# A change to a kernel

A Trainium2 kernel in Tile for eight cores. Each change is traced through the code before it is run; then its result is given, and at the end why.

## The inputs

From the reference program:

~~~python
D_MODEL = 1024
BATCH = 1
SEQ = 512
DEPTH = 2
N_MIXERS = 2
N_NSA_LAYERS = (DEPTH + N_MIXERS - 1) // N_MIXERS
N_DIFF_LAYERS = DEPTH // N_MIXERS
REL_BUCKETS = 32
REL_MAX_DIST = 128
N_BIAS_MAPS = 16
NSA_HEADS = 16
NSA_GROUPS = 4
NSA_HPG = NSA_HEADS // NSA_GROUPS
NSA_HEAD_DIM = D_MODEL // NSA_HEADS
NSA_WIDTH = NSA_HEADS * NSA_HEAD_DIM
NSA_KV = NSA_GROUPS * NSA_HEAD_DIM
CMP_BLOCK = 32
CMP_STRIDE = 16
CMP_HIDDEN = 2 * NSA_HEAD_DIM
SEL_BLOCK = 64
SEL_TOPK = 8
WINDOW = 512
NSA_QBLOCK = 64
NSA_SPLIT_SIZES = [NSA_WIDTH] + [NSA_KV] * 6 + [3 * NSA_HEADS, NSA_WIDTH]
NSA_IN = sum(NSA_SPLIT_SIZES)
DIFF_HEADS = 8
DIFF_HALF = D_MODEL // (2 * DIFF_HEADS)
DIFF_VDIM = 2 * DIFF_HALF
DIFF_WIDTH = DIFF_HEADS * DIFF_VDIM
DIFF_IN = 4 * DIFF_WIDTH
DIFF_QBLOCK = 128
NEG = -1e30
BIG = 1e9
EPS = 1e-6
kernel_name = "hybrid_nsa_diffattn_sandwich"
_drawn_inputs = setup_float32
def setup_float32(seed: int = 0) -> dict:
    key = jax.random.key(0)
    ks = jax.random.split(key, 20)
    nrm = jax.random.normal
    f32 = jnp.float32
    A, Bn = N_NSA_LAYERS, N_DIFF_LAYERS
    ld = CMP_BLOCK * NSA_HEAD_DIM
    return {
        "x": nrm(ks[0], (BATCH, SEQ, D_MODEL), f32),
        "rel_bias_table": 0.3 * nrm(ks[1], (REL_BUCKETS, N_BIAS_MAPS), f32),
        "norm_pre": 1.0 + 0.05 * nrm(ks[2], (DEPTH, D_MODEL), f32),
        "norm_post": 1.0 + 0.05 * nrm(ks[3], (DEPTH, D_MODEL), f32),
        "nsa_w_in": nrm(ks[4], (A, D_MODEL, NSA_IN), f32) * D_MODEL ** -0.5,
        "nsa_cmp_pe_k": 0.5 * nrm(ks[5], (A, CMP_BLOCK, NSA_HEAD_DIM), f32),
        "nsa_cmp_w1_k": nrm(ks[6], (A, ld, CMP_HIDDEN), f32) * ld ** -0.5,
        "nsa_cmp_w2_k": nrm(ks[7], (A, CMP_HIDDEN, NSA_HEAD_DIM), f32) * CMP_HIDDEN ** -0.5,
        "nsa_cmp_pe_v": 0.5 * nrm(ks[8], (A, CMP_BLOCK, NSA_HEAD_DIM), f32),
        "nsa_cmp_w1_v": nrm(ks[9], (A, ld, CMP_HIDDEN), f32) * ld ** -0.5,
        "nsa_cmp_w2_v": nrm(ks[10], (A, CMP_HIDDEN, NSA_HEAD_DIM), f32) * CMP_HIDDEN ** -0.5,
        "nsa_w_out": nrm(ks[11], (A, NSA_WIDTH, D_MODEL), f32) * NSA_WIDTH ** -0.5,
        "diff_w_in": nrm(ks[12], (Bn, D_MODEL, DIFF_IN), f32) * D_MODEL ** -0.5,
        "diff_lambda_q1": 0.1 * nrm(ks[13], (Bn, DIFF_HALF), f32),
        "diff_lambda_k1": 0.1 * nrm(ks[14], (Bn, DIFF_HALF), f32),
        "diff_lambda_q2": 0.1 * nrm(ks[15], (Bn, DIFF_HALF), f32),
        "diff_lambda_k2": 0.1 * nrm(ks[16], (Bn, DIFF_HALF), f32),
        "diff_subln": 1.0 + 0.05 * nrm(ks[17], (Bn, DIFF_WIDTH), f32),
        "diff_w_out": nrm(ks[18], (Bn, DIFF_WIDTH, D_MODEL), f32) * DIFF_WIDTH ** -0.5,
    }
def setup_float32(seed=0):
    import zlib
    import numpy as np
    out = dict(_drawn_inputs(seed))
    spreads = {}
    factors = {'diff_lambda_k1': 2.86, 'diff_lambda_k2': 3.076}
    for name, (base, spread) in spreads.items():
        noise = np.random.default_rng([zlib.crc32(name.encode()), seed]).standard_normal(out[name].shape)
        drawn = base * np.exp(spread * noise) if base else spread * noise
        out[name] = __import__('jax').numpy.asarray(drawn.astype(out[name].dtype))
    for name, factor in factors.items():
        out[name] = (out[name] * factor).astype(out[name].dtype)
    return out
def setup_inputs():
    return {k: jnp.asarray(v).astype(jnp.bfloat16) for k, v in setup_float32(0).items()}
~~~

## The kernel

This version passes the check below.

~~~python
import math
import numpy as np
import ml_dtypes
from concourse import mybir
import concourse.bass as bass
BF = mybir.dt.bfloat16
F32 = mybir.dt.float32
AF = mybir.ActivationFunctionType
OP = mybir.AluOpType
AX = mybir.AxisListType
RG = [list(range(8))]
MESH = ("core_a", "core_b", "hbm")
EPS = 1e-6
NEG = -1e30
LAMBDA_INIT = 0.8 - 0.6 * math.exp(-0.3)
NJ = 1040
J0 = 32
WX = 872
XNEAR = 225
def input_shard_spec():
    return {"rel_bias_table": (None, MESH)}
def _rel_bucket(n):
    n = np.maximum(n, 0)
    nf = np.maximum(n, 1).astype(np.float32)
    large = 16 + (np.log(nf / np.float32(16)) / np.float32(math.log(8.0)) * np.float32(16)).astype(np.int32)
    return np.where(n < 16, n, np.minimum(large, 31))
def _consts():
    dist = 512 - np.arange(NJ)
    onehot = np.zeros((33, NJ), np.float32)
    for j, d in enumerate(dist):
        onehot[32 if d < 0 else int(_rel_bucket(np.array(d))), j] = 1.0
    rev = np.zeros((128, 2, 128), np.float32)
    for p in range(128):
        for hh in range(2):
            rev[p, hh, 127 - (hh * 64 + p % 64)] = 1.0
    ident = np.eye(128, dtype=np.float32)
    m = np.arange(128)
    quad = (m[:, None] % 32 == m[None, :] % 32).astype(np.float32)
    blk = np.zeros((128, 4), np.float32)
    for p in range(128):
        if p % 32 != 31:
            blk[p, p // 32] = 1.0
    anyc = np.ones((128, 1), np.float32)
    anyc[:31, 0] = 0.0
    onehot[31, :] -= 1.0
    f = np.concatenate([quad, blk, anyc], axis=1)
    b = np.concatenate([rev.reshape(128, 256), ident], axis=1).astype(ml_dtypes.bfloat16)
    return onehot.astype(ml_dtypes.bfloat16), b, f
def kernel(tc, ins, outs):
    nc = tc.nc
    V, A, G, PE = nc.vector, nc.scalar, nc.gpsimd, nc.tensor
    onehot_np, cb_np, cf_np = _consts()
    onehot_d = nc.inline_tensor(onehot_np, name="c_onehot")
    cb_d = nc.inline_tensor(cb_np, name="c_bf")
    cf_d = nc.inline_tensor(cf_np, name="c_f32")
    rv_d = nc.dram_tensor("rv_scratch", [2, NJ], BF)
    x = ins["x"][0]
    w_in = ins["nsa_w_in"][0].rearrange("(k p) c -> p k c", p=128)
    dw_in = ins["diff_w_in"][0].rearrange("(k p) c -> p k c", p=128)
    with tc.sbuf_pool(name="sb", bufs=1) as sb, \
         tc.psum_pool(name="p_s", bufs=4) as p_s, \
         tc.psum_pool(name="p_m", bufs=2) as p_m, \
         tc.psum_pool(name="p_o", bufs=2) as p_o, \
         tc.manual_schedule(engines={mybir.EngineType.PE}):
        def T(shape, dt, name):
            return sb.tile(shape, dt, name=name)
        def MM(shape, name, dt=F32):
            return p_m.tile(shape, dt, name=name, tag="mm")
        def SS(shape, name, dt=F32):
            return p_s.tile(shape, dt, name=name, tag="ss")
        def OO(shape, name):
            return p_o.tile(shape, F32, name=name, tag="oo")
        warm = T([128, 512], BF, "warm")
        V.memset(warm[:], 0.0)
        ones = T([128, 128], BF, "ones")
        V.memset(ones[:], 1.0)
        mhalf = T([128, 4], F32, "mhalf")
        V.memset(mhalf[:], -0.5)
        tab = T([33, 2], BF, "tab")
        V.memset(tab[32:33, :], NEG)
        Vn = T([128, 4, 128], BF, "Vn")
        V2 = T([128, 4, 128], BF, "V2")
        hs = T([128, 2, 32], F32, "hs")
        V.memset(hs[:], 0.0)
        Pc = T([128, 2, 4, 32], BF, "Pc")
        V.memset(Pc[:], 0.0)
        gp8 = T([8, 128], BF, "gp8")
        oneh = T([33, NJ], BF, "oneh")
        cb = T([128, 384], BF, "cb")
        cf = T([128, 133], F32, "cf")
        xn = T([128, 4, 1024], BF, "xn")
        W1 = T([128, 8, 646], BF, "W1")
        A.dma_start(out=tab[0:32, :], in_=ins["rel_bias_table"][:, :])
        A.dma_start(out=oneh[:], in_=onehot_d[:, :])
        A.dma_start(out=gp8[:], in_=ins["norm_pre"][0].rearrange("(k p) -> k p", p=128))
        nc.sync.dma_start(out=cb[:], in_=cb_d[:, :])
        for t in range(4):
            nc.sync.dma_start(out=xn[:, t, :], in_=x[128 * t:128 * t + 128, :])
        pid = nc.partition_id()
        grp = pid // 2
        w_kv = w_in[:, :, 1024:2560].rearrange("p k (s c) -> p k s c", s=6)
        def load_kv(dst, first, step):
            for i in range(2):
                nc.sync.dma_start(out=W1[:, :, dst + 64 * i:dst + 64 * i + 64], in_=w_kv[:, :, first + i * step, bass.ds(grp * 64, 64)])
        nc.sync.dma_start(out=W1[:, :, 0:128], in_=w_in[:, :, bass.ds(pid * 128, 128)])
        load_kv(256, 2, 2)
        load_kv(384, 3, 2)
        nc.sync.dma_start(out=W1[:, :, 512:640], in_=w_in[:, :, bass.ds(pid * 128 + 2608, 128)])
        nc.sync.dma_start(out=W1[:, :, 640:646], in_=w_in[:, :, bass.ds(pid * 6 + 2560, 6)])
        load_kv(128, 0, 1)
        rev = cb[:, 0:256].rearrange("p (a b) -> p a b", a=2)
        ident = cb[:, 256:384]
        quad = cf[:, 0:128]
        blk = cf[:, 128:132]
        anyc = cf[:, 132:133]
        def heat(n, tile, width):
            for _ in range(n):
                PE.matmul(tile[:, 0:width], lhsT=warm[:, 0:128], rhs=warm[:, 0:width], start=True, stop=True, skip_group_check=True)
        pb = [MM([128, 512], "pb0"), MM([128, 512], "pb1"), OO([128, 512], "pb2")]
        heat(4, pb[0], 512)
        rv = T([2, NJ], BF, "rv")
        WT = T([128, 2, WX], BF, "WT")
        for i, (a, b) in enumerate(((0, 512), (512, 1024), (1024, NJ))):
            PE.matmul(pb[i][0:2, 0:b - a], lhsT=tab[:, :], rhs=oneh[:, a:b], start=True, stop=True, skip_group_check=True)
            if i == 1:
                A.activation(rv[:, a:b], pb[i][0:2, 0:b - a], AF.Copy)
            else:
                V.tensor_copy(rv[:, a:b], pb[i][0:2, 0:b - a])
        G.dma_start(out=rv_d[:, :], in_=rv[:])
        def rsqrt_mean(src, width, name, n=1):
            v = T([128, n], F32, name + "_v")
            r = T([128, n], F32, name + "_r")
            V.tensor_scalar(v[:], src, 1.0 / width, EPS, op0=OP.mult, op1=OP.add)
            G.tensor_tensor(r[:], v[:], mhalf[:, 0:n], op=OP.pow)
            return r
        pgp = p_o.tile([128, 8], BF, name="pgp", tag="oo")
        PE.transpose(pgp[:], gp8[:], ident[0:8, 0:8])
        gpf = T([128, 8], F32, "gpf")
        V.tensor_copy(gpf[:], pgp[:])
        xg = T([128, 8, 512], BF, "xg")
        xj = T([128, 1024], BF, "xj")
        sx = T([128, 4], F32, "sx")
        rn = T([128, 4], F32, "rn")
        rh = T([128, 4], F32, "rh")
        rq = T([128, 4], F32, "rq")
        rhi = T([128, 4], BF, "rhi")
        rlo = T([128, 4], F32, "rlo")
        dg = T([128, 2, 4, 128], BF, "dg")
        for v in range(2):
            tx = [SS([128, 4, 256], "tx", BF) for i in range(2)]
            for tt in range(2):
                t = 2 * v + tt
                A.activation(xj[:], xn[:, t, :], AF.Square, accum_out=sx[:, t:t + 1])
                for k in range(8):
                    PE.transpose(tx[k // 4][:, k % 4, 128 * tt:128 * tt + 128], xn[:, t, 128 * k:128 * k + 128], ident)
            c = slice(2 * v, 2 * v + 2)
            r_ = rsqrt_mean(sx[:, c], 1024, "rn%d" % v, 2)
            for k in range(8):
                if v == 1 and k in (2, 5, 7):
                    A.activation(xg[:, k, 256 * v:256 * v + 256], tx[k // 4][:, k % 4, :], AF.Copy, scale=gpf[:, k:k + 1])
                else:
                    V.tensor_scalar(xg[:, k, 256 * v:256 * v + 256], tx[k // 4][:, k % 4, :], gpf[:, k:k + 1], None, op0=OP.mult)
            if v == 0:
                for h in range(2):
                    base = rv_d[h:h + 1, J0:J0 + 1]
                    src = bass.AP(tensor=base.tensor, offset=base.offset, ap=[[1, 64], [64, 2], [1, WX]])
                    G.dma_start(out=WT[64 * h:64 * h + 64, :, :], in_=src)
            V.tensor_copy(rhi[:, c], r_[:])
            V.tensor_tensor(rlo[:, c], r_[:], rhi[:, c], op=OP.subtract)
            for t in range(2 * v, 2 * v + 2):
                V.tensor_scalar(dg[:, 0, t, :], ident, r_[:, t - 2 * v:t - 2 * v + 1], None, op0=OP.mult)
                A.activation(dg[:, 1, t, :], ident, AF.Copy, scale=rlo[:, t:t + 1])
            G.tensor_copy(rn[:, c], r_[:])
            G.tensor_scalar(rh[:, c], r_[:], 0.5, None, op0=OP.mult)
            G.tensor_scalar(rq[:, c], r_[:], 0.25, None, op0=OP.mult)
        C1 = T([128, 32, 128], BF, "C1")
        G.tensor_copy(C1[:, 0, 0:1], rn[:, 3:4])
        for i, s in enumerate("kv"):
            nc.sync.dma_start(out=C1[64 * i:64 * i + 64, :, :],
                              in_=ins["nsa_cmp_w1_" + s][0].rearrange("(j d) h -> d j h", d=64))
        nc.sync.dma_start(out=cf[:], in_=cf_d[:, :])
        pe = T([32, 128], BF, "pe")
        W2k = T([128, 2, 64], BF, "W2k")
        W2v = T([128, 64], BF, "W2v")
        for i, s in enumerate("kv"):
            nc.sync.dma_start(out=pe[:, 64 * i:64 * i + 64], in_=ins["nsa_cmp_pe_" + s][0])
        for i in range(2):
            nc.sync.dma_start(out=W2k[:, i, :], in_=ins["nsa_cmp_w2_k"][0])
        nc.sync.dma_start(out=W2v[:], in_=ins["nsa_cmp_w2_v"][0])
        WO = T([128, 8, 1024], BF, "WO")
        wo_r = ins["nsa_w_out"][0].rearrange("(k p) c -> p k c", p=128)
        for i in range(4):
            nc.sync.dma_start(out=WO[:, 2 * i:2 * i + 2, :], in_=wo_r[:, 2 * i:2 * i + 2, :])
        xres = T([128, 2, 256], BF, "xres")
        gpost = T([128, 2, 256], BF, "gpost")
        gpre2 = T([128, 256], BF, "gpre2")
        for q in range(4):
            sl = slice(32 * q, 32 * q + 32)
            cs = slice(256 * q, 256 * q + 256)
            nc.sync.dma_start(out=xres[sl, :, :], in_=x.rearrange("(v t) c -> t v c", v=2)[bass.ds(pid * 32, 32), :, cs])
            nc.sync.dma_start(out=gpost[sl, :, :], in_=ins["norm_post"][:, cs].unsqueeze(0).to_broadcast([32, 2, 256]))
            nc.sync.dma_start(out=gpre2[sl, :], in_=ins["norm_pre"][1, cs].unsqueeze(0).to_broadcast([32, 256]))
        D1 = T([128, 8, 4, 128], BF, "D1")
        def load_d1(i):
            nc.sync.dma_start(out=D1[:, :, i, :], in_=dw_in[:, :, bass.ds(pid * 128 + 1024 * i, 128)])
        load_d1(0)
        load_d1(1)
        lamv = T([128, 4, 64], BF, "lamv")
        for i, n in enumerate(("q1", "k1", "q2", "k2")):
            nc.sync.dma_start(out=lamv[:, i, :], in_=ins["diff_lambda_" + n][0:1, :].to_broadcast([128, 64]))
        sub = T([128, 128], BF, "sub")
        nc.sync.dma_start(out=sub[:], in_=ins["diff_subln"][0:1, bass.ds(pid * 128, 128)].to_broadcast([128, 128]))
        WO2 = T([128, 8, 1024], BF, "WO2")
        wo2_r = ins["diff_w_out"][0].rearrange("(k p) c -> p k c", p=128)
        qT = T([128, 512], BF, "qT")
        KA = T([128, 512], BF, "KA")
        KB = T([128, 512], BF, "KB")
        kvc = T([128, 544], BF, "kvc")
        rb = T([128, 512], F32, "rb")
        def proj1(p_, c0, v):
            for k in range(8):
                PE.matmul(p_[:, 256 * v:256 * v + 256], lhsT=W1[:, k, c0:c0 + 128], rhs=xg[:, k, 256 * v:256 * v + 256],
                          start=(k == 0), stop=(k == 7), skip_group_check=True)
        pq_ = MM([128, 512], "pq")
        heat(2, pq_, 512)
        proj1(pq_, 0, 0)
        proj1(pq_, 0, 1)
        pk_ = MM([128, 512], "pk")
        proj1(pk_, 256, 0)
        prb = OO([128, 512], "prb")
        for v in range(2):
            c = slice(256 * v, 256 * v + 256)
            for i in range(2):
                PE.matmul(prb[:, c], lhsT=ones[:], rhs=dg[:, i, 2 * v:2 * v + 2].rearrange("p a b -> p (a b)"),
                          start=(i == 0), stop=(i == 1), skip_group_check=True)
            A.activation(rb[:, c], prb[:, c], AF.Copy)
        proj1(pk_, 256, 1)
        V.scalar_tensor_tensor(qT[:], pq_[:], 0.125, rb[:], op0=OP.mult, op1=OP.mult)
        V.tensor_tensor(KA[:], pk_[:], rb[:], op=OP.mult)
        V.tensor_copy(KB[0:64, :], KA[64:128, :])
        A.activation(KB[64:128, :], KA[0:64, :], AF.Copy)
        pkv_ = MM([128, 512], "pkv")
        heat(4, pkv_, 512)
        class Att:
            def __init__(self, q, kk, t, name):
                self.t, self.name = t, name
                n = 128 * (t + 1)
                S = [SS([128, 512], "S") for h in range(2)]
                for h in range(2):
                    PE.matmul(S[h][:, 0:n], lhsT=q[64 * h:64 * h + 64, 128 * t:128 * t + 128],
                              rhs=kk[h][64 * h:64 * h + 64, 0:n], start=True, stop=False)
                a = max(0, n - 256)
                x0 = XNEAR + (128 if t == 0 else 0)
                for hh in range(2):
                    for h in range(2):
                        PE.matmul(S[h][:, a:n], lhsT=rev[64 * h:64 * h + 64, hh, :],
                                  rhs=WT[64 * h:64 * h + 64, hh, x0:x0 + n - a], start=False, stop=(hh == 1))
                self.P = T([128, 2, n], BF, "P" + name)
                self.l = T([128, 2], F32, "l" + name)
                for h in range(2):
                    nm = T([128, 1], F32, "nm%s%d" % (name, h))
                    V.tensor_reduce(nm[:], S[h][:, 0:n], axis=AX.X, op=OP.max, negate=True)
                    A.activation(self.P[:, h, :], S[h][:, 0:n], AF.Exp, bias=nm[:, 0:1], accum_out=self.l[:, h:h + 1])
            def transpose(self, num):
                t, name = self.t, self.name
                co = T([128, 2], F32, "co" + name)
                V.reciprocal(co[:], self.l[:])
                V.tensor_tensor(co[:], co[:], num, op=OP.mult)
                m = 2 * (t + 1)
                tp = MM([128, m, 128], "tp", BF)
                self.PT = T([128, m, 128], BF, "PT" + name)
                for h in range(2):
                    V.tensor_scalar(self.P[:, h, :], self.P[:, h, :], co[:, h:h + 1], None, op0=OP.mult)
                    for i in range(t + 1):
                        PE.transpose(tp[:, h * (t + 1) + i, :], self.P[:, h, 128 * i:128 * i + 128], ident)
                if t < 2:
                    A.activation(self.PT[:], tp[:], AF.Copy)
                else:
                    V.tensor_copy(self.PT[:, 0:t + 1, :], tp[:, 0:t + 1, :])
                    A.activation(self.PT[:, t + 1:m, :], tp[:, t + 1:m, :], AF.Copy)
            def values(self, out, vt):
                t = self.t
                for h in range(2):
                    for kt in range(t + 1):
                        PE.matmul(out(h), lhsT=self.PT[:, h * (t + 1) + kt, :], rhs=vt(kt), start=False, stop=False, skip_group_check=True)
        def open_o(name):
            O = OO([128, 2, 128], name)
            PE.matmul(O[:].rearrange("p a b -> p (a b)"), lhsT=warm[:, 0:128], rhs=warm[:, 0:256], start=True, stop=False, skip_group_check=True)
            return O
        kks = {1: (KA, KB), 2: (KB, KA)}
        att = {}
        O1 = {}
        def S1(b, t):
            att[b, t] = Att(qT, kks[b], t, "a%d%d" % (b, t))
        tz = T([128, 4, 134], F32, "tz")
        zs = T([128, 4, 128], F32, "zs")
        gr = T([128, 4, 6], F32, "gr")
        def natural1(t):
            p_ = MM([128, 262], "pnat")
            for k in range(8):
                PE.matmul(p_[:], lhsT=xg[:, k, 128 * t:128 * t + 128], rhs=W1[:, k, 384:646], start=(k == 0), stop=(k == 7))
            A.activation(tz[:, t, :], p_[:, 128:262], AF.Tanh, scale=rh[:, t:t + 1])
            A.activation(Vn[:, t, :], p_[:, 0:128], AF.Copy, scale=rn[:, t:t + 1])
            V.scalar_tensor_tensor(zs[:, t, :], tz[:, t, 0:128], 1.0, p_[:, 128:256], op0=OP.add, op1=OP.mult)
            G.tensor_scalar(gr[:, t, :], tz[:, t, 128:134], 1.0, rq[:, t:t + 1], op0=OP.add, op1=OP.mult)
        def tp1(b, t):
            att[b, t].transpose(gr[:, t, b:b + 4:3])
        def pv1(b, t):
            if t // 2 not in O1:
                O1[t // 2] = open_o("O1")
            att[b, t].values(lambda h: O1[t // 2][:, t % 2, 64 * h:64 * h + 64], lambda kt: Vn[:, kt, 64 * (b - 1):64 * b])
        he = T([128, 2, 32], F32, "he")
        hb = T([128, 2, 32], BF, "hb")
        kcT = T([128, 32], BF, "kcT")
        hv4 = T([128, 4, 32], BF, "hv4")
        V4 = T([128, 4, 64], BF, "V4")
        cm = T([128, 2, 4], F32, "cm")
        cl = T([128, 2, 4], F32, "cl")
        cs_ = T([128, 2, 4, 31], F32, "cs_")
        PcT = T([128, 2, 128], BF, "PcT")
        ph = {}
        def kvc_half(v):
            proj1(pkv_, 128, v)
            if v == 1:
                V.tensor_tensor(kvc[:, 0:512], pkv_[:], rb[:], op=OP.mult)
        def compress_pe():
            ppe = MM([128, 32], "ppe", BF)
            PE.transpose(ppe[:, :], pe[:, :], ident[0:32, 0:32])
            V.tensor_copy(kvc[:, 512:544], ppe[:, :])
        def compress_a(j0, j1):
            if j0 == 0:
                ph[0] = [SS([128, 33], "ph") for i in range(2)]
            for j in range(j0, j1):
                for i in range(2):
                    PE.matmul(ph[0][i][:], lhsT=C1[64 * i:64 * i + 64, j, :],
                              rhs=kvc[64 * i:64 * i + 64, j:j + 513:16], start=(j == 0), stop=(j == 31))
            if j1 == 32:
                for i in range(2):
                    V.tensor_copy(hpe[:, i, :], ph[0][i][:, 32:33])
                    V.tensor_scalar(hs[:, i, 0:31], ph[0][i][:, 0:31], hpe[:, i, :], None, op0=OP.add)
                A.activation(he[:], hs[:], AF.Tanh, scale=0.5)
                V.scalar_tensor_tensor(hb[:], he[:], 1.0, hs[:], op0=OP.add, op1=OP.mult)
        hpe = T([128, 2, 1], F32, "hpe")
        def compress_b():
            pkc = MM([128, 96], "pkc")
            PE.matmul(pkc[:, 0:32], lhsT=W2k[:].rearrange("p a b -> p (a b)"), rhs=hb[:, 0, :], start=True, stop=True, skip_group_check=True)
            V.tensor_scalar(kcT[:], pkc[:, 0:32], 0.5, None, op0=OP.mult)
            V.tensor_scalar(hv4[:], hb[:, 1:2, :].to_broadcast([128, 4, 32]), 0.5, None, op0=OP.mult)
            PE.matmul(pkc[:, 32:96], lhsT=hv4[:].rearrange("p a b -> p (a b)"), rhs=W2v[:], start=True, stop=True, skip_group_check=True)
            V.tensor_tensor(V4[:], pkc[:, 32:96].unsqueeze(1).to_broadcast([128, 4, 64]),
                            blk.unsqueeze(2).to_broadcast([128, 4, 64]), op=OP.mult)
        def compress_c():
            Sc = [SS([128, 4, 32], "Sc") for h in range(2)]
            for t in range(4):
                for h in range(2):
                    PE.matmul(Sc[h][:, t, 0:31], lhsT=qT[64 * h:64 * h + 64, 128 * t:128 * t + 128],
                              rhs=kcT[64 * h:64 * h + 64, 0:31], start=True, stop=False, skip_group_check=True)
                for hh in range(2):
                    xc = 384 - 128 * t
                    for h in range(2):
                        PE.matmul(Sc[h][:, t, 0:31], lhsT=rev[64 * h:64 * h + 64, hh, :],
                                  rhs=WT[64 * h:64 * h + 64, hh, xc:xc + 481:16],
                                  start=False, stop=(hh == 1), skip_group_check=True)
            for h in range(2):
                V.tensor_reduce(cm[:, h, :], Sc[h][:, :, 0:31], axis=AX.X, op=OP.max)
                V.tensor_tensor(cs_[:, h], Sc[h][:, :, 0:31], cm[:, h, :].unsqueeze(2).to_broadcast([128, 4, 31]), op=OP.subtract)
            A.activation(cs_[:], cs_[:], AF.Exp)
            V.tensor_reduce(cl[:], cs_[:], axis=AX.X, op=OP.add)
            V.reciprocal(cl[:], cl[:])
            V.tensor_tensor(cl[:], cl[:], gr[:].rearrange("p t (h b) -> p h t b", h=2)[:, :, :, 0], op=OP.mult)
            V.tensor_scalar(cl[:, :, 0], cl[:, :, 0], anyc, None, op0=OP.mult)
            V.tensor_tensor(Pc[:, :, :, 0:31], cs_[:], cl[:].unsqueeze(3).to_broadcast([128, 2, 4, 31]), op=OP.mult)
        def compress_d():
            ptc = MM([128, 2, 128], "ptc", BF)
            for h in range(2):
                PE.transpose(ptc[:, h, :], Pc[:, h].rearrange("p a b -> p (a b)"), ident)
            V.tensor_copy(PcT[:], ptc[:])
        og = T([128, 4, 128], BF, "og")
        def pvc(t):
            O = O1[t // 2]
            for h in range(2):
                PE.matmul(O[:, t % 2, 64 * h:64 * h + 64], lhsT=PcT[:, h, :], rhs=V4[:, t, :], start=False, stop=True, skip_group_check=True)
            V.tensor_tensor(og[:, t, :], O[:, t % 2, :], zs[:, t, :], op=OP.mult)
        def send_heads(src, hv, name):
            pt = MM([128, 2, 128], name + "_pt", BF)
            for i in range(2):
                PE.transpose(pt[:, i, :], src[:, 2 * hv + i, :], ident)
            oT = T([128, 8, 32], BF, name + "_oT")
            V.tensor_copy(oT[:].rearrange("p s f -> p (s f)"), pt[:].rearrange("p a b -> p (a b)"))
            oA = T([128, 8, 32], BF, name + "_oA")
            with tc.collective(replica_groups=RG, shared_outs=[oA[:]], sems=1, stream=name) as cc:
                (recv,) = cc.sems
                inc = cc.remote_dma_broadcast_einops(oA[:], oT[:], remote_sem=recv, rearrange="R p S f -> S p R f")
                cc.wait_inc(recv, inc, acquire=[oA[:]])
            return oA
        def allgather(dst, src, pat, name):
            with tc.collective(replica_groups=RG, shared_outs=[dst[:]], sems=1, stream=name) as cc:
                (recv,) = cc.sems
                inc = cc.remote_dma_broadcast_einops(dst[:], src[:], remote_sem=recv, repeat=pat)
                cc.wait_inc(recv, inc, acquire=[dst[:]])
        class Out:
            def __init__(self, oA, wo, layer, name):
                self.oA, self.wo, self.layer, self.name = oA, wo, layer, name
                self.y = MM([128, 256], name + "_y")
            def mm(self, r0, r1):
                for r in range(r0, r1):
                    for q in range(4):
                        PE.matmul(self.y[32 * q:32 * q + 32, :], lhsT=self.oA[:, r, :], rhs=self.wo[:, r, 256 * q:256 * q + 256],
                                  start=(r == 0), stop=(r == 7), skip_group_check=True, tile_position=(0, 32 * q))
            def squares(self):
                name = self.name
                junk = T([128, 256], BF, name + "_junk")
                self.ss = T([128, 1], F32, name + "_ss")
                A.activation(junk[:], self.y[:], AF.Square, accum_out=self.ss[:])
                self.gy = T([128, 256], F32, name + "_gy")
                V.tensor_tensor(self.gy[:], self.y[:], gpost[:, self.layer, :], op=OP.mult)
            def rstd(self):
                pr = MM([128, 1], self.name + "_p")
                PE.matmul(pr[:], lhsT=quad, rhs=self.ss[:], start=True, stop=True)
                self.r = rsqrt_mean(pr[:], 1024, self.name + "_n")
            def add(self, resid, odt):
                res = T([128, 256], odt, self.name + "_res")
                V.scalar_tensor_tensor(res[:], self.gy[:], self.r[:, 0:1], resid, op0=OP.mult, op1=OP.add)
                return res
        x1 = {}
        U = {}
        u2 = {}
        s3 = {}
        def xsq(hv):
            s3[hv] = T([128, 3], F32, "s3%d" % hv)
            jx = T([128, 256], BF, "jx%d" % hv)
            A.activation(jx[:], xres[:, hv, :], AF.Square, accum_out=s3[hv][:, 2:3])
        def cross(hv, o):
            jx = T([128, 256], BF, "jy%d" % hv)
            A.activation(jx[:], o.gy[:], AF.Square, accum_out=s3[hv][:, 0:1])
            jz = T([128, 256], F32, "jz%d" % hv)
            V.tensor_tensor_reduce(out=jz[:], in0=o.gy[:], in1=xres[:, hv, :], scale=2.0, scalar=0.0, op0=OP.mult, op1=OP.add, accum_out=s3[hv][:, 1:2])
        def second_norm(hv, o):
            name = "n2%d" % hv
            p3 = MM([128, 3], name + "_p")
            PE.matmul(p3[:], lhsT=quad, rhs=s3[hv][:], start=True, stop=True)
            p3s = T([128, 3], F32, name + "_s")
            V.tensor_copy(p3s[:], p3[:])
            w = T([128, 1], F32, name + "_w")
            r = o.r[:, 0:1]
            V.scalar_tensor_tensor(w[:], p3s[:, 0:1], r, p3s[:, 1:2], op0=OP.mult, op1=OP.add)
            V.scalar_tensor_tensor(w[:], w[:], r, p3s[:, 2:3], op0=OP.mult, op1=OP.add)
            r2 = rsqrt_mean(w[:], 1024, name)
            x1[hv] = o.add(xres[:, hv, :], F32)
            u2[hv] = T([128, 2, 128], BF, "u2%d" % hv)
            V.scalar_tensor_tensor(u2[hv][:].rearrange("p a b -> p (a b)"), x1[hv][:], r2[:, 0:1], gpre2[:], op0=OP.mult, op1=OP.mult)
        def send_u(hv):
            pt = MM([128, 2, 128], "pu2", BF)
            for j in range(2):
                PE.transpose(pt[:, j, :], u2[hv][:, j, :], ident)
            u2T = T([128, 8, 32], BF, "u2T%d" % hv)
            V.tensor_copy(u2T[:].rearrange("p (q j) t -> p j q t", q=4), pt[:].rearrange("p j (q t) -> p j q t", q=4))
            U[hv] = T([128, 8, 8, 32], BF, "U%d" % hv)
            allgather(U[hv], u2T, "R p k f -> S p k R f", "ag%d" % hv)
        q2 = T([128, 512], BF, "q2")
        k2 = T([128, 512], BF, "k2")
        tz2 = T([128, 4, 128], F32, "tz2")
        z2 = T([128, 4, 128], F32, "z2")
        subh = T([128, 128], F32, "subh")
        def proj2(hv, i):
            u, dst = U[hv], (q2, k2)[i]
            p_ = MM([128, 256], "pproj2")
            for k in range(8):
                PE.matmul(p_[:], lhsT=D1[:, k, i, :], rhs=u[:, k, :, :].rearrange("p a b -> p (a b)"), start=(k == 0), stop=(k == 7))
            A.activation(dst[:, 256 * hv:256 * hv + 256], p_[:], AF.Copy, scale=0.125 if i == 0 else 1.0)
        def natural2(t):
            u, tt = U[t // 2], t % 2
            p_ = MM([128, 256], "pnat2")
            for k in range(8):
                PE.matmul(p_[:], lhsT=u[:, k, 4 * tt:4 * tt + 4, :].rearrange("p a b -> p (a b)"), rhs=D1[:, k, 2:4, :], start=(k == 0), stop=(k == 7))
            A.activation(tz2[:, t, :], p_[:, 128:256], AF.Tanh, scale=0.5)
            V.tensor_copy(V2[:, t, :], p_[:, 0:128])
            V.scalar_tensor_tensor(z2[:, t, :], tz2[:, t, :], 1.0, p_[:, 128:256], op0=OP.add, op1=OP.mult)
            G.tensor_tensor(z2[:, t, :], z2[:, t, :], subh[:], op=OP.mult)
        lp = T([128, 2, 64], F32, "lp")
        le = T([128, 2], F32, "le")
        mapw = T([128, 2], F32, "mapw")
        def lam():
            G.tensor_scalar(subh[:], sub[:], 0.5 * (1.0 - LAMBDA_INIT), None, op0=OP.mult)
            for i in range(2):
                G.tensor_tensor(lp[:, i, :], lamv[:, 2 * i, :], lamv[:, 2 * i + 1, :], op=OP.mult)
            V.tensor_reduce(le[:], lp[:], axis=AX.X, op=OP.add)
            A.activation(le[:], le[:], AF.Exp)
            G.memset(mapw[:, 0:1], 1.0)
            V.tensor_tensor(mapw[:, 1:2], le[:, 1:2], le[:, 0:1], op=OP.subtract)
            V.tensor_scalar(mapw[:, 1:2], mapw[:, 1:2], -LAMBDA_INIT, None, op0=OP.add)
        od = T([128, 4, 128], BF, "od")
        O2 = {}
        def S2(t):
            att[3, t] = Att(q2, (k2, k2), t, "d%d" % t)
        def tp2(t):
            att[3, t].transpose(mapw[:])
        def pv2(t):
            if t // 2 not in O2:
                O2[t // 2] = open_o("O2")
            o = O2[t // 2][:, t % 2, :]
            att[3, t].values(lambda m: o, lambda kt: V2[:, kt, :])
            jd = T([128, 128], BF, "jd%d" % t)
            sd = T([128, 1], F32, "sd%d" % t)
            A.activation(jd[:], o, AF.Square, accum_out=sd[:])
            rd = rsqrt_mean(sd[:], 128, "rd%d" % t)
            V.scalar_tensor_tensor(od[:, t, :], o, rd[:, 0:1], z2[:, t, :], op0=OP.mult, op1=OP.mult)
        ov = outs[0][0].rearrange("(v r t) c -> v t r c", v=2, t=32)
        def finish(hv, o):
            fin = o.add(x1[hv][:], BF)
            FA = T([128, 8, 256], BF, "FA%d" % hv)
            allgather(FA, fin, "R p f -> S p R f", "fin%d" % hv)
            for q in range(4):
                eng = nc.scalar if hv == 1 and q % 2 else nc.sync
                eng.dma_start(out=ov[hv][:, :, 256 * q:256 * q + 256], in_=FA[32 * q:32 * q + 32, :, :])
        S1(1, 0)
        S1(2, 0)
        natural1(0)
        S1(1, 1)
        natural1(1)
        tp1(1, 0)
        tp1(2, 0)
        S1(2, 1)
        kvc_half(0)
        pv1(1, 0)
        pv1(2, 0)
        S1(1, 2)
        kvc_half(1)
        tp1(1, 1)
        tp1(2, 1)
        natural1(2)
        pv1(1, 1)
        pv1(2, 1)
        compress_pe()
        S1(2, 2)
        compress_a(0, 16)
        tp1(1, 2)
        compress_a(16, 32)
        S1(1, 3)
        natural1(3)
        compress_b()
        tp1(2, 2)
        compress_c()
        pv1(1, 2)
        S1(2, 3)
        pv1(2, 2)
        compress_d()
        tp1(1, 3)
        pvc(0)
        pvc(1)
        pvc(2)
        pv1(1, 3)
        oA0 = send_heads(og, 0, "a0")
        tp1(2, 3)
        xsq(0)
        xsq(1)
        lam()
        pv1(2, 3)
        pvc(3)
        oA1 = send_heads(og, 1, "a1")
        V.tensor_copy(D1[:, :, 2:4, 0:1].rearrange("p k i c -> p k (i c)"), oA1[:, :, 0:2])
        load_d1(2)
        load_d1(3)
        y0 = Out(oA0, WO, 0, "o10")
        y0.mm(0, 8)
        y0.squares()
        y1 = Out(oA1, WO, 0, "o11")
        y1.mm(0, 4)
        y0.rstd()
        cross(0, y0)
        y1.mm(4, 8)
        second_norm(0, y0)
        y1.squares()
        y1.rstd()
        cross(1, y1)
        second_norm(1, y1)
        send_u(0)
        send_u(1)
        V.tensor_copy(WO2[:, :, 0:1], U[1][:, 0, :, 0:1])
        for i in range(4):
            nc.sync.dma_start(out=WO2[:, 2 * i:2 * i + 2, :], in_=wo2_r[:, 2 * i:2 * i + 2, :])
        proj2(0, 1)
        proj2(0, 0)
        S2(0)
        natural2(0)
        S2(1)
        proj2(1, 1)
        proj2(1, 0)
        tp2(0)
        S2(2)
        natural2(1)
        pv2(0)
        S2(3)
        tp2(1)
        natural2(2)
        pv2(1)
        natural2(3)
        tp2(2)
        oB0 = send_heads(od, 0, "b0")
        pv2(2)
        tp2(3)
        pv2(3)
        w0 = Out(oB0, WO2, 1, "o20")
        w0.mm(0, 4)
        oB1 = send_heads(od, 1, "b1")
        w0.mm(4, 8)
        w0.squares()
        w0.rstd()
        finish(0, w0)
        w1 = Out(oB1, WO2, 1, "o21")
        w1.mm(0, 8)
        w1.squares()
        w1.rstd()
        finish(1, w1)
~~~

## The check

Each version is built for the chip and then run in the instruction-level simulator with its race detector on. The run must end, and the outputs must be finite and agree with the reference within bounds. A version can fail by a data race, a semaphore race, a deadlock, NaN or inf, wrong values, a read of memory that it has not written, or a refusal by the build. The simulator fills memory that was never written with NaN and refuses most reads of bytes that still belong to an earlier tile. Tile gives a tile its slot at its first write; tiles of one tag take their slots in the order in which the code first writes them, while other ready work may be reordered; a deadlock over slots is found when the kernel is built. The race detector takes semaphore waits and drains, with what follows from them, as order. Queue order serves between TensorE's matmuls and transposes, except in the row-tile case below; on another engine it does not order a compute instruction's write after an earlier compute instruction's read, whatever the distance. It also counts as data races, when nothing orders them, two engines on one PSUM bank and 32-partition quadrant, reads included; two matmuls from different row tiles of one tiling mode into one bank and quadrant; and two Pool instructions in which different Q7 cores both read or both write the same 16 partitions, the cores being counted from each operand's start partition. A wait on an engine's compute instruction covers its earlier compute instructions. Most reads of SBUF or PSUM bytes last written under another tensor's name are refused, padding included.

## Change 1, to the kernel above

~~~diff
--- before.py
+++ after.py
@@ -103,36 +103,35 @@
             for i in range(2):
                 nc.sync.dma_start(out=W1[:, :, dst + 64 * i:dst + 64 * i + 64], in_=w_kv[:, :, first + i * step, bass.ds(grp * 64, 64)])
         nc.sync.dma_start(out=W1[:, :, 0:128], in_=w_in[:, :, bass.ds(pid * 128, 128)])
-        load_kv(256, 2, 2)
-        load_kv(384, 3, 2)
-        nc.sync.dma_start(out=W1[:, :, 512:640], in_=w_in[:, :, bass.ds(pid * 128 + 2608, 128)])
-        nc.sync.dma_start(out=W1[:, :, 640:646], in_=w_in[:, :, bass.ds(pid * 6 + 2560, 6)])
-        load_kv(128, 0, 1)
         rev = cb[:, 0:256].rearrange("p (a b) -> p a b", a=2)
         ident = cb[:, 256:384]
         quad = cf[:, 0:128]
         blk = cf[:, 128:132]
         anyc = cf[:, 132:133]
-        def heat(n, tile, width):
+        def heat(n, width=256):
+            d = OO([128, 512], "heat")
             for _ in range(n):
-                PE.matmul(tile[:, 0:width], lhsT=warm[:, 0:128], rhs=warm[:, 0:width], start=True, stop=True, skip_group_check=True)
-        pb = [MM([128, 512], "pb0"), MM([128, 512], "pb1"), OO([128, 512], "pb2")]
-        heat(4, pb[0], 512)
-        rv = T([2, NJ], BF, "rv")
-        WT = T([128, 2, WX], BF, "WT")
-        for i, (a, b) in enumerate(((0, 512), (512, 1024), (1024, NJ))):
-            PE.matmul(pb[i][0:2, 0:b - a], lhsT=tab[:, :], rhs=oneh[:, a:b], start=True, stop=True, skip_group_check=True)
-            if i == 1:
-                A.activation(rv[:, a:b], pb[i][0:2, 0:b - a], AF.Copy)
-            else:
-                V.tensor_copy(rv[:, a:b], pb[i][0:2, 0:b - a])
-        G.dma_start(out=rv_d[:, :], in_=rv[:])
+                PE.matmul(d[:, 0:width], lhsT=warm[:, 0:128], rhs=warm[:, 0:width], start=True, stop=True, skip_group_check=True)
         def rsqrt_mean(src, width, name, n=1):
             v = T([128, n], F32, name + "_v")
             r = T([128, n], F32, name + "_r")
             V.tensor_scalar(v[:], src, 1.0 / width, EPS, op0=OP.mult, op1=OP.add)
             G.tensor_tensor(r[:], v[:], mhalf[:, 0:n], op=OP.pow)
             return r
+        heat(8, 512)
+        rv = T([2, NJ], BF, "rv")
+        WT = T([128, 2, WX], BF, "WT")
+        def bias_row():
+            pb = [MM([128, 512], "pb0"), MM([128, 512], "pb1"), OO([128, 512], "pb2")]
+            for i, (a, b) in enumerate(((0, 512), (512, 1024), (1024, NJ))):
+                PE.matmul(pb[i][0:2, 0:b - a], lhsT=tab[:, :], rhs=oneh[:, a:b], start=True, stop=True, skip_group_check=True)
+                if i == 1:
+                    A.activation(rv[:, a:b], pb[i][0:2, 0:b - a], AF.Copy)
+                else:
+                    V.tensor_copy(rv[:, a:b], pb[i][0:2, 0:b - a])
+            nc.sync.dma_start(out=rv_d[:, :], in_=rv[:])
+            load_kv(256, 2, 2)
+            load_kv(384, 3, 2)
         pgp = p_o.tile([128, 8], BF, name="pgp", tag="oo")
         PE.transpose(pgp[:], gp8[:], ident[0:8, 0:8])
         gpf = T([128, 8], F32, "gpf")
@@ -151,12 +150,14 @@
             for tt in range(2):
                 t = 2 * v + tt
                 A.activation(xj[:], xn[:, t, :], AF.Square, accum_out=sx[:, t:t + 1])
+                if t == 1:
+                    bias_row()
                 for k in range(8):
                     PE.transpose(tx[k // 4][:, k % 4, 128 * tt:128 * tt + 128], xn[:, t, 128 * k:128 * k + 128], ident)
             c = slice(2 * v, 2 * v + 2)
             r_ = rsqrt_mean(sx[:, c], 1024, "rn%d" % v, 2)
             for k in range(8):
-                if v == 1 and k in (2, 5, 7):
+                if v == 1 and k in (5, 7):
                     A.activation(xg[:, k, 256 * v:256 * v + 256], tx[k // 4][:, k % 4, :], AF.Copy, scale=gpf[:, k:k + 1])
                 else:
                     V.tensor_scalar(xg[:, k, 256 * v:256 * v + 256], tx[k // 4][:, k % 4, :], gpf[:, k:k + 1], None, op0=OP.mult)
@@ -165,6 +166,10 @@
                     base = rv_d[h:h + 1, J0:J0 + 1]
                     src = bass.AP(tensor=base.tensor, offset=base.offset, ap=[[1, 64], [64, 2], [1, WX]])
                     G.dma_start(out=WT[64 * h:64 * h + 64, :, :], in_=src)
+                G.tensor_copy(W1[:, 0, 512:513], r_[:, 0:1])
+                nc.sync.dma_start(out=W1[:, :, 512:640], in_=w_in[:, :, bass.ds(pid * 128 + 2608, 128)])
+                nc.sync.dma_start(out=W1[:, :, 640:646], in_=w_in[:, :, bass.ds(pid * 6 + 2560, 6)])
+                load_kv(128, 0, 1)
             V.tensor_copy(rhi[:, c], r_[:])
             V.tensor_tensor(rlo[:, c], r_[:], rhi[:, c], op=OP.subtract)
             for t in range(2 * v, 2 * v + 2):
@@ -208,8 +213,8 @@
         lamv = T([128, 4, 64], BF, "lamv")
         for i, n in enumerate(("q1", "k1", "q2", "k2")):
             nc.sync.dma_start(out=lamv[:, i, :], in_=ins["diff_lambda_" + n][0:1, :].to_broadcast([128, 64]))
-        sub = T([128, 128], BF, "sub")
-        nc.sync.dma_start(out=sub[:], in_=ins["diff_subln"][0:1, bass.ds(pid * 128, 128)].to_broadcast([128, 128]))
+        sub = T([128, 1], BF, "sub")
+        nc.sync.dma_start(out=sub[:], in_=ins["diff_subln"][0:1, bass.ds(pid * 128, 128)].rearrange("o p -> p o"))
         WO2 = T([128, 8, 1024], BF, "WO2")
         wo2_r = ins["diff_w_out"][0].rearrange("(k p) c -> p k c", p=128)
         qT = T([128, 512], BF, "qT")
@@ -222,7 +227,6 @@
                 PE.matmul(p_[:, 256 * v:256 * v + 256], lhsT=W1[:, k, c0:c0 + 128], rhs=xg[:, k, 256 * v:256 * v + 256],
                           start=(k == 0), stop=(k == 7), skip_group_check=True)
         pq_ = MM([128, 512], "pq")
-        heat(2, pq_, 512)
         proj1(pq_, 0, 0)
         proj1(pq_, 0, 1)
         pk_ = MM([128, 512], "pk")
@@ -239,8 +243,6 @@
         V.tensor_tensor(KA[:], pk_[:], rb[:], op=OP.mult)
         V.tensor_copy(KB[0:64, :], KA[64:128, :])
         A.activation(KB[64:128, :], KA[0:64, :], AF.Copy)
-        pkv_ = MM([128, 512], "pkv")
-        heat(4, pkv_, 512)
         class Att:
             def __init__(self, q, kk, t, name):
                 self.t, self.name = t, name
@@ -320,9 +322,10 @@
         PcT = T([128, 2, 128], BF, "PcT")
         ph = {}
         def kvc_half(v):
-            proj1(pkv_, 128, v)
-            if v == 1:
-                V.tensor_tensor(kvc[:, 0:512], pkv_[:], rb[:], op=OP.mult)
+            p_ = MM([128, 512], "pkv")
+            proj1(p_, 128, v)
+            c = slice(256 * v, 256 * v + 256)
+            V.tensor_tensor(kvc[:, c], p_[:, c], rb[:, c], op=OP.mult)
         def compress_pe():
             ppe = MM([128, 32], "ppe", BF)
             PE.transpose(ppe[:, :], pe[:, :], ident[0:32, 0:32])
@@ -381,12 +384,16 @@
             for h in range(2):
                 PE.matmul(O[:, t % 2, 64 * h:64 * h + 64], lhsT=PcT[:, h, :], rhs=V4[:, t, :], start=False, stop=True, skip_group_check=True)
             V.tensor_tensor(og[:, t, :], O[:, t % 2, :], zs[:, t, :], op=OP.mult)
-        def send_heads(src, hv, name):
+        def send_heads(src, hv, name, gain=None):
             pt = MM([128, 2, 128], name + "_pt", BF)
             for i in range(2):
                 PE.transpose(pt[:, i, :], src[:, 2 * hv + i, :], ident)
             oT = T([128, 8, 32], BF, name + "_oT")
-            V.tensor_copy(oT[:].rearrange("p s f -> p (s f)"), pt[:].rearrange("p a b -> p (a b)"))
+            src_ = pt[:].rearrange("p a b -> p (a b)")
+            if gain is None:
+                V.tensor_copy(oT[:].rearrange("p s f -> p (s f)"), src_)
+            else:
+                V.tensor_scalar(oT[:].rearrange("p s f -> p (s f)"), src_, gain, None, op0=OP.mult)
             oA = T([128, 8, 32], BF, name + "_oA")
             with tc.collective(replica_groups=RG, shared_outs=[oA[:]], sems=1, stream=name) as cc:
                 (recv,) = cc.sems
@@ -461,7 +468,7 @@
         k2 = T([128, 512], BF, "k2")
         tz2 = T([128, 4, 128], F32, "tz2")
         z2 = T([128, 4, 128], F32, "z2")
-        subh = T([128, 128], F32, "subh")
+        subh = T([128, 1], F32, "subh")
         def proj2(hv, i):
             u, dst = U[hv], (q2, k2)[i]
             p_ = MM([128, 256], "pproj2")
@@ -474,9 +481,8 @@
             for k in range(8):
                 PE.matmul(p_[:], lhsT=u[:, k, 4 * tt:4 * tt + 4, :].rearrange("p a b -> p (a b)"), rhs=D1[:, k, 2:4, :], start=(k == 0), stop=(k == 7))
             A.activation(tz2[:, t, :], p_[:, 128:256], AF.Tanh, scale=0.5)
-            V.tensor_copy(V2[:, t, :], p_[:, 0:128])
+            A.activation(V2[:, t, :], p_[:, 0:128], AF.Copy)
             V.scalar_tensor_tensor(z2[:, t, :], tz2[:, t, :], 1.0, p_[:, 128:256], op0=OP.add, op1=OP.mult)
-            G.tensor_tensor(z2[:, t, :], z2[:, t, :], subh[:], op=OP.mult)
         lp = T([128, 2, 64], F32, "lp")
         le = T([128, 2], F32, "le")
         mapw = T([128, 2], F32, "mapw")
@@ -518,44 +524,44 @@
         natural1(0)
         S1(1, 1)
         natural1(1)
+        S1(2, 1)
         tp1(1, 0)
         tp1(2, 0)
-        S1(2, 1)
         kvc_half(0)
+        S1(1, 2)
         pv1(1, 0)
         pv1(2, 0)
-        S1(1, 2)
+        tp1(1, 1)
         kvc_half(1)
-        tp1(1, 1)
         tp1(2, 1)
+        S1(2, 2)
         natural1(2)
         pv1(1, 1)
         pv1(2, 1)
         compress_pe()
-        S1(2, 2)
-        compress_a(0, 16)
+        natural1(3)
+        S1(1, 3)
         tp1(1, 2)
-        compress_a(16, 32)
-        S1(1, 3)
-        natural1(3)
+        compress_a(0, 32)
+        tp1(2, 2)
+        S1(2, 3)
+        pv1(1, 2)
         compress_b()
-        tp1(2, 2)
+        pv1(2, 2)
         compress_c()
-        pv1(1, 2)
-        S1(2, 3)
-        pv1(2, 2)
+        tp1(1, 3)
+        heat(3)
         compress_d()
-        tp1(1, 3)
+        pv1(1, 3)
         pvc(0)
         pvc(1)
+        tp1(2, 3)
+        oA0 = send_heads(og, 0, "a0")
         pvc(2)
-        pv1(1, 3)
-        oA0 = send_heads(og, 0, "a0")
-        tp1(2, 3)
+        pv1(2, 3)
         xsq(0)
         xsq(1)
         lam()
-        pv1(2, 3)
         pvc(3)
         oA1 = send_heads(og, 1, "a1")
         V.tensor_copy(D1[:, :, 2:4, 0:1].rearrange("p k i c -> p k (i c)"), oA1[:, :, 0:2])
@@ -571,42 +577,48 @@
         y1.mm(4, 8)
         second_norm(0, y0)
         y1.squares()
+        heat(3)
         y1.rstd()
         cross(1, y1)
+        heat(3)
         second_norm(1, y1)
+        heat(3)
         send_u(0)
+        heat(6)
         send_u(1)
         V.tensor_copy(WO2[:, :, 0:1], U[1][:, 0, :, 0:1])
         for i in range(4):
             nc.sync.dma_start(out=WO2[:, 2 * i:2 * i + 2, :], in_=wo2_r[:, 2 * i:2 * i + 2, :])
         proj2(0, 1)
         proj2(0, 0)
+        natural2(0)
         S2(0)
-        natural2(0)
         S2(1)
+        natural2(1)
         proj2(1, 1)
+        tp2(0)
         proj2(1, 0)
-        tp2(0)
+        tp2(1)
         S2(2)
-        natural2(1)
         pv2(0)
+        natural2(2)
         S2(3)
-        tp2(1)
-        natural2(2)
         pv2(1)
         natural2(3)
         tp2(2)
-        oB0 = send_heads(od, 0, "b0")
+        oB0 = send_heads(od, 0, "b0", subh[:, 0:1])
         pv2(2)
         tp2(3)
+        heat(2)
         pv2(3)
         w0 = Out(oB0, WO2, 1, "o20")
-        w0.mm(0, 4)
-        oB1 = send_heads(od, 1, "b1")
-        w0.mm(4, 8)
+        w0.mm(0, 6)
+        oB1 = send_heads(od, 1, "b1", subh[:, 0:1])
+        w0.mm(6, 8)
         w0.squares()
         w0.rstd()
         finish(0, w0)
+        heat(4)
         w1 = Out(oB1, WO2, 1, "o21")
         w1.mm(0, 8)
         w1.squares()
~~~

### Trace

1. The diff in order.
   - W1 loads: `load_kv(256..)` and `load_kv(384..)` move into `bias_row`. The 512:646 columns and `load_kv(128,0,1)` move to v == 0, behind a Pool write to `W1[:, 0, 512:513]`.
   - `heat` now takes its own tile, `d = OO([128, 512], "heat")`, of tag "oo" in `p_o` (bufs=2).
   - `bias_row()` runs at t == 1. The rv store moves from the Pool queue to sync.
   - ScalarE xg share: k in (5, 7).
   - `sub` and `subh` become [128, 1].
   - `heat(2, pq_, 512)`, the early `pkv_` tile and its `heat(4)` go. `kvc_half` takes an "mm" tile per half.
   - `send_heads` gains `gain`. `natural2` copies V2 on ScalarE and drops the subh product.
   - The main sequence is reordered, with `heat` calls inserted.

2. W1 loads. Could a projection read columns not yet loaded? `proj1(pq_, 0, ..)` reads 0:128, loaded first. `proj1(pk_, 256, ..)` reads 256:384, and `natural1` reads 384:646. `kvc_half` reads 128:256. All these loads are issued in code before their readers, so Tile records the dependencies. `G.tensor_copy(W1[:, 0, 512:513], r_[:, 0:1])` writes one bf16 column from SBUF on Pool, which is legal, and the load of 512:640 writes over it with a tracked dependency. Closed.

3. bias row. `tab` and `oneh` are loaded on the ScalarE queue, and row 32 of tab is memset. `pb` takes two "mm" tiles and one "oo" tile. `rv` is filled on 0:512, 512:1024 and 1024:1040, then stored to `rv_d`. The WT loads follow in code at v == 0 after t == 1, so the DRAM write precedes the reads in code and carries a semaphore. The tx tiles are of tag "ss", so the matmuls inside `bias_row` do not share their banks. Closed.

4. `sub` [128, 1] by `rearrange("o p -> p o")`: the source is 128 contiguous values, one per partition. `lam` writes `subh` on Pool from SBUF, and `gain` is `subh[:, 0:1]`, an fp32 per-partition scalar. After `PE.transpose(pt[:, i, :], src[:, 2 * hv + i, :], ident)` the partition is the channel, so the subln factor lands on the channel that it used to multiply along the free dim. The RMS factor is per token and is unchanged. The values agree up to rounding.

5. `kvc_half(0)` writes columns 0:256 of one "mm" tile and multiplies out only these; half 1 does 256:512. `rb` is full by then, and `compress_a` reads `kvc` after both halves and `compress_pe`. No unwritten column is read.

6. "ss" slots (4): S1(1,0), S1(2,0), S1(1,1), S1(2,1), S1(1,2), and so on take two each. Each S is released by its reduce and its exp, neither of which needs a later PE instruction. `ph` is taken at `compress_a(0, 32)` and read by VectorE directly afterwards, and Sc is read likewise. No cycle over "ss".

7. "mm" slots (2): `tp`, `pnat`, `pkv`, `ppe`, `pkc` and `ptc` are all drained by copies that need no later matmul. With `w0` open from `w0.mm(0, 6)`, `b1_pt` takes the other slot and frees it at its copy into oT. With y0 and y1 both live, y0 ends at `y0.squares()`, before `y0.rstd()` asks for a slot. Closed.

8. "oo" slots (2), listed by first write in code order:
   - the initial `heat(8, 512)` tile
   - `pgp`
   - `pb2`
   - `prb`
   - O1[0] at `pv1(1, 0)`
   - O1[1] at `pv1(1, 2)` (t // 2 = 1)
   - the tile of `heat(3)` after `tp1(1, 3)`

   Up to O1[1] each older tile ends early: the first heat has no reader, pgp ends at the gpf copy, pb2 at the rv copy, and prb at the rb copies. So O1[0] and O1[1] get the two slots.

9. Does either O1 tile end before that `heat(3)`? The printed order is:
   ~~~
   compress_c()
   tp1(1, 3)
   heat(3)
   compress_d()
   pv1(1, 3)
   pvc(0)
   pvc(1)
   ~~~
   `pvc(0)` and `pvc(1)` add into `O = O1[t // 2]`, which is O1[0], and then read it for `og`. So O1[0] is released only after `pvc(1)`. O1[1] is still to be used by `pv1(1, 3)`, `pvc(2)`, `pv1(2, 3)` and `pvc(3)`. Both slots are live at the heat tile's first write.

10. Could the heat matmuls slide behind `pvc(1)`? The pools are opened under `tc.manual_schedule(engines={mybir.EngineType.PE})`, so TensorE keeps the written order: the three heat matmuls precede `compress_d`'s transposes and the matmuls of `pvc(0)`. The heat tile waits for a release of O1[0], whose last accessors follow from `pvc(1)` matmuls queued behind the heat on the same engine. That is a cycle. The tag offers no third slot: 4 + 2 + 2 tiles of one bank fill the eight banks, and `bufs=2` fixes the count for this tag.

11. Before this change `heat` wrote into a tile passed to it (`pb[0]`, `pq_`, `pkv_`), and between O1[1]'s opening and `pvc(3)` nothing asked for an "oo" slot. So the passing version had no such demand, and the new call is what adds it.

12. The other inserted heats. Those from `y1.squares()` to `send_u(1)` come after `pvc(3)`, when both O1 tiles have ended, and the heats only replace one another. `heat(2)` before `pv2(3)` finds O2[0] finished at `pv2(1)`, with O2[1] alone live. `heat(4)` after `finish(0, w0)` finds both O2 tiles done, `pv2(3)` having passed. No further cycle there.

13. Weighing. The input loads, the gain move and the halved kvc all close. The slot cycle at `heat(3)` between `tp1(1, 3)` and `compress_d()` depends only on the code order of TensorE and on the count of "oo" slots, so it holds on every schedule. It should be met while the kernel is built, before any value is computed. The forecast is a deadlock over the "oo" slots.

Verdict before the run: it deadlocks (chance of passing: 4 in 100).

### Result

The version deadlocked.

~~~text
concourse.bass_interp.DeadlockException: Deadlock detected!
Tile heat_824 (needed by I-825, InstMatmult from kernel.py::114) is waiting for a slot of tag 'oo' of pool 'p_o' (bufs=2); all of that tag's slots are held by O1_524, O1_751.
If the tiles on a line above must be live at the same time, raise bufs= for their tag or give some of them another tag.
Core 0, ins I-826, InstMatmult from kernel.py::114 deadlocked waiting for instruction I-825, InstMatmult from kernel.py::114 to start in instruction I-826
Core 0, ins I-827, InstMatmult from kernel.py::114 deadlocked waiting for instruction I-826, InstMatmult from kernel.py::114 to start in instruction I-827
Core 0, ins I-829, InstMatmult from kernel.py::379 deadlocked waiting for instruction I-827, InstMatmult from kernel.py::114 to start in instruction I-829
Core 0, ins I-830, InstMatmult from kernel.py::379 deadlocked waiting for instruction I-829, InstMatmult from kernel.py::379 to start in instruction I-830
Core 0, ins I-831, InstTensorCopy from kernel.py::380 deadlocked waiting for instruction I-829, InstMatmult from kernel.py::379 to complete in instruction I-831
Core 0, ins I-831, InstTensorCopy from kernel.py::380 deadlocked waiting for instruction I-830, InstMatmult from kernel.py::379 to complete in instruction I-831
Core 0, ins I-832, InstMatmult from kernel.py::287 deadlocked waiting for instruction I-830, InstMatmult from kernel.py::379 to start in instruction I-832
Core 0, ins I-833, InstMatmult from kernel.py::287 deadlocked waiting for instruction I-832, InstMatmult from kernel.py::287 to start in instruction I-833
Core 0, ins I-834, InstMatmult from kernel.py::287 deadlocked waiting for instruction I-833, InstMatmult from kernel.py::287 to start in instruction I-834
Core 0, ins I-835, InstMatmult from kernel.py::287 deadlocked waiting for instruction I-834, InstMatmult from concourse/kernel
~~~

## Trying a fix

Steps 9 and 10 found it: `heat_824` is the tile of `heat(3)` before `compress_d()`, and `O1_524` and `O1_751` are O1[0] and O1[1], holding both 'oo' slots. The heat can take a tile of a tag whose holders end without later TensorE work; "mm" is such a tag.

~~~diff
--- before.py
+++ after.py
@@ -109,6 +109,6 @@
         blk = cf[:, 128:132]
         anyc = cf[:, 132:133]
-        def heat(n, width=256):
-            d = OO([128, 512], "heat")
+        def heat(n, width=256, alloc=OO):
+            d = alloc([128, 512], "heat")
             for _ in range(n):
                 PE.matmul(d[:, 0:width], lhsT=warm[:, 0:128], rhs=warm[:, 0:width], start=True, stop=True, skip_group_check=True)
@@ -551,5 +551,5 @@
         compress_c()
         tp1(1, 3)
-        heat(3)
+        heat(3, 256, MM)
         compress_d()
         pv1(1, 3)
~~~

The heat takes the "mm" slot of `pkc`, whose last reader forms `V4` on VectorE; the other slot holds `tp` of `tp1(1, 3)`. Neither needs a later matmul, and the heat tile has no reader, so `ptc` follows freely. One bank per tile leaves the total at eight. The other heats keep "oo", where no O tile blocks them. The remaining risk is a second fault in the reordered loads or the one-column `sub` load, which seems small. Chance of passing: 88 in 100.

The patched version passed the check.

The run confirms that a tile of tag "mm" for this one heat ends the slot cycle, and that nothing behind it fails; the patched version was not run on a chip. The patch cures the fault and keeps every heat of the change. It gives up a little freedom in "mm": `heat(3, 256, MM)` waits there for the readers of an earlier tile, and `ptc` shares two slots with it. No other call needs mending.

## Why change 1 failed

Under `tc.manual_schedule`, TensorE keeps the written order, so a tile that it writes can wait only for a slot whose holder ends without TensorE work written later. `bufs=2` gives tag "oo" two slots, and at the `heat(3)` before `compress_d()` the two O1 tiles hold both until TensorE work written behind that heat. Before the change, `heat` wrote into a tile handed to it, and nothing asked for an "oo" slot between the opening of the second O1 and the end of the first.

On a chip. The build stops while the instructions are being ordered, so no program exists and nothing reaches a chip.

The trace in hindsight. The forecast was right. Steps 8 to 10 decided it, by the list of first writes of tag "oo", the last uses of both O1 tiles and the fixed TensorE order; they hold, and so does step 11. Up to that heat the tag has seven takers for two slots.

The deadlock did not test the closings of steps 2 to 5, the slots of steps 6 and 7 behind that heat, or the other heats of step 12, since the build stopped first. The patched version passed with those lines unchanged, the later `heat(2)` on its "oo" slot included.

To carry over. When a helper is changed to take its own tile of a shared tag, list the tag's first writes in code order at each call. Where a manually ordered engine makes the tile's first write, check that an older holder can end without any instruction that this engine runs after that write.
